# A change to a kernel

A Trainium2 kernel in Tile. Each change is traced through the code before it is run; then its result is given, and at the end why.

## The inputs

From the reference program:

~~~python
D_MODEL = 1024
BATCH = 1
SEQ = 1024
DEPTH = 1
MEM_LEN = 256
MIX_WIDTH = D_MODEL
GDN_HEADS = 4
GDN_HEAD_DIM = 128
GDN_WIDTH = GDN_HEADS * GDN_HEAD_DIM
CFM_WIDTH = MIX_WIDTH - GDN_WIDTH
GDN_SHORT_CONV = 4
CHUNK = 64
CFM_KERNEL = 31
XATTN_HEADS = 4
XATTN_HEAD_DIM = D_MODEL // XATTN_HEADS
D_FF = 2816
FFN_CONV = 3
EPS = 1e-6
IN_COLS = 4 * GDN_WIDTH + 2 * GDN_HEADS + 2 * CFM_WIDTH
kernel_name = "hybrid_gdn_conformer_xattn_convffn"
_drawn_inputs = setup_inputs
def setup_inputs(seed: int = 0) -> dict:
    key = jax.random.key(seed)
    ks = jax.random.split(key, 24)
    f32 = jnp.float32
    def nrm(k, shape, scale):
        return jax.random.normal(k, shape, f32) * scale
    x = nrm(ks[0], (BATCH, SEQ, D_MODEL), 1.0)
    mem = nrm(ks[1], (BATCH, MEM_LEN, D_MODEL), 1.0)
    norm_g = 1.0 + nrm(ks[2], (DEPTH, 6, D_MODEL), 0.05)
    w_in = nrm(ks[3], (DEPTH, D_MODEL, IN_COLS), D_MODEL ** -0.5)
    gdn_conv_w = nrm(ks[4], (DEPTH, GDN_SHORT_CONV, 3 * GDN_WIDTH), GDN_SHORT_CONV ** -0.5)
    gdn_a_log = jnp.log(jax.random.uniform(ks[5], (DEPTH, GDN_HEADS), f32, 1.0, 16.0))
    dt = jnp.exp(jax.random.uniform(ks[6], (DEPTH, GDN_HEADS), f32,
                                    math.log(1e-3), math.log(1e-1)))
    gdn_dt_bias = dt + jnp.log(-jnp.expm1(-dt))
    gdn_norm_g = 1.0 + nrm(ks[7], (DEPTH, GDN_HEAD_DIM), 0.05)
    cfm_dw_w = nrm(ks[8], (DEPTH, CFM_KERNEL, CFM_WIDTH), CFM_KERNEL ** -0.5)
    cfm_dw_b = nrm(ks[9], (DEPTH, CFM_WIDTH), 0.02)
    cfm_ln_g = 1.0 + nrm(ks[10], (DEPTH, CFM_WIDTH), 0.05)
    cfm_ln_b = nrm(ks[11], (DEPTH, CFM_WIDTH), 0.02)
    w_out = nrm(ks[12], (DEPTH, MIX_WIDTH, D_MODEL), MIX_WIDTH ** -0.5)
    mem_norm_g = 1.0 + nrm(ks[13], (DEPTH, D_MODEL), 0.05)
    xa_w_q = nrm(ks[14], (DEPTH, D_MODEL, D_MODEL), D_MODEL ** -0.5)
    xa_w_kv = nrm(ks[15], (DEPTH, D_MODEL, 2 * D_MODEL), D_MODEL ** -0.5)
    xa_w_o = nrm(ks[16], (DEPTH, D_MODEL, D_MODEL), D_MODEL ** -0.5)
    ffn_w_up = nrm(ks[17], (DEPTH, D_MODEL, 2 * D_FF), D_MODEL ** -0.5)
    ffn_conv_w = nrm(ks[18], (DEPTH, FFN_CONV, 2 * D_FF), FFN_CONV ** -0.5)
    ffn_conv_b = nrm(ks[19], (DEPTH, 2 * D_FF), 0.02)
    ffn_w_down = nrm(ks[20], (DEPTH, D_FF, D_MODEL), D_FF ** -0.5)
    return {"x": x, "mem": mem, "norm_g": norm_g, "w_in": w_in, "gdn_conv_w": gdn_conv_w,
            "gdn_a_log": gdn_a_log, "gdn_dt_bias": gdn_dt_bias, "gdn_norm_g": gdn_norm_g,
            "cfm_dw_w": cfm_dw_w, "cfm_dw_b": cfm_dw_b, "cfm_ln_g": cfm_ln_g, "cfm_ln_b": cfm_ln_b,
            "w_out": w_out, "mem_norm_g": mem_norm_g, "xa_w_q": xa_w_q, "xa_w_kv": xa_w_kv,
            "xa_w_o": xa_w_o, "ffn_w_up": ffn_w_up, "ffn_conv_w": ffn_conv_w,
            "ffn_conv_b": ffn_conv_b, "ffn_w_down": ffn_w_down}
def setup_inputs(seed=0):
    import zlib
    import numpy as np
    out = dict(_drawn_inputs(seed))
    spreads = {}
    factors = {'cfm_ln_b': 4.841, 'ffn_conv_b': 4.067}
    for name, (base, spread) in spreads.items():
        noise = np.random.default_rng([zlib.crc32(name.encode()), seed]).standard_normal(out[name].shape)
        drawn = base * np.exp(spread * noise) if base else spread * noise
        out[name] = __import__('jax').numpy.asarray(drawn.astype(out[name].dtype))
    for name, factor in factors.items():
        out[name] = (out[name] * factor).astype(out[name].dtype)
    return out
~~~

## The kernel

This version passes the check below. Parts that the changes do not touch are left out, as marked.

~~~python
from collections import deque
from contextlib import ExitStack
import concourse.bass as bass
import concourse.tile as tile
from concourse import mybir
from concourse._compat import with_exitstack
F32 = mybir.dt.float32
F32R = mybir.dt.float32r
I32 = mybir.dt.int32
AF = mybir.ActivationFunctionType
ALU = mybir.AluOpType
AX = mybir.AxisListType
PSUM = bass.MemoryType.PSUM
DRAM = bass.MemoryType.DRAM
P = 128
T = 1024
D = 1024
KT = 8
M = 256
H = 4
NC = 8
NFF = 22
EPS = 1e-6
O_CONV = 0
O_DW = O_CONV + 12 * 4
O_DB = O_DW + 4 * 31
O_LG = O_DB + 4
O_LB = O_LG + 4
O_FW = O_LB + 4
O_FB = O_FW + 44 * 3
O_GN = O_FB + 44
O_G2 = O_GN + 1
O_GM = O_G2 + 8
O_AL = O_GM + 8
O_DT = O_AL + 4
NPAR = O_DT + 4
C_ID = 0
C_TRI = 128
# ... lines 39 to 45 stand in the diff
    ctx: ExitStack,
    tc: tile.TileContext,
    x, mem, memt, gains, params, cst, w_in, w_ab, w_kv, w_qt, w_o, w_out, w_up, w_down, out,
):
    nc = tc.nc
    act, dve, pe, sync = nc.scalar, nc.vector, nc.tensor, nc.sync
    def pool(name, bufs=1, side=None, space=None):
        kw = {} if space is DRAM else {"reuse_waits": "tile"}
        if side is not None:
            kw["side"] = side
        if space is not None:
# ... lines 57 to 63 stand in the diff
    mix_d = dram.tile([P, H, T], F32, name="mix_d")
    cv_d = dram.tile([P, 4, T], F32, name="cv_d")
    gc_d = dram.tile([NC * H, P], F32, name="gc_d")
    u_d = dram.tile([H, 4, NC, B, B], F32, name="u_d")
    x_d = dram.tile([H, 4, NC, B, B], F32, name="x_d")
    h1_d = dram.tile([NC, P, D], F32, name="h1_d")
    h2_d = dram.tile([NC, P, D], F32, name="h2_d")
    const = ctx.enter_context(pool("const"))
    wpool = ctx.enter_context(pool("wpool"))
    par = const.tile([P, NPAR], F32, name="par")
    ident = const.tile([P, P], F32, name="ident")
    eps = const.tile([P, 1], F32, name="eps")
    nc.gpsimd.memset(eps, EPS)
    psum_es = [ExitStack()]
    psum_pool = [None]
    def set_psum(**tags):
        psum_es[0].close()
        psum_es[0] = ExitStack()
        psum_pool[0] = (psum_es[0].enter_context(pool("ps", space=PSUM)), tags)
    def psum(tag, name):
        p, tags = psum_pool[0]
        return p.tile([P, 512], F32, tag=tag, name=name, bufs=tags[tag])
    def small(n, name, bufs=2, dtype=F32):
        return const.tile([P, n], dtype, tag=f"sm_{name}", name=name, bufs=bufs)
    def row_gain(i, pool):
        g = pool.tile([P, D], F32, tag="gb", name=f"gb{i}", bufs=1)
        sync.dma_start(out=g, in_=gains[i:i + 1, :].to_broadcast([P, D]))
        return g
    def split(w, raw, gain=None):
        if gain is None:
            act.activation(w[:, 0], raw, AF.Copy)
            dve.tensor_tensor(w[:, 1], raw, w[:, 0], op=ALU.subtract)
        else:
            act.activation(w[:, 0], raw, AF.Identity, scale=gain)
            dve.scalar_tensor_tensor(out=w[:, 1], in0=raw, scalar=gain, in1=w[:, 0],
# ... lines 99 to 110 stand in the diff
            nm, src, gain, extra = specs[w_next[0]]
            if extra and wx_pool[0] is None:
                break
# ... lines 114 to 122 stand in the diff
        return w_ready[name]
    for j in range(8):
# ... lines 125 to 154 stand in the diff
        dve.tensor_scalar(y, a.bitcast(I32), 1, None, op0=ALU.logical_shift_right)
        dve.tensor_scalar(y, y, -1.0, float(0x5F3759DF), op0=ALU.mult, op1=ALU.add)
        yf = y.bitcast(F32)
        for _ in range(3):
            dve.scalar_tensor_tensor(out=u, in0=yf, scalar=-0.5, in1=yf, op0=ALU.mult, op1=ALU.mult)
            dve.tensor_tensor(u, u, a, op=ALU.mult)
            dve.scalar_tensor_tensor(out=yf, in0=u, scalar=1.5, in1=yf, op0=ALU.add, op1=ALU.mult)
        return yf
    def sqrt_r(ssq, n, name, d=D):
        a = small(n, f"{name}_a")
        y = small(n, f"{name}_y")
        u = small(n, f"{name}_u")
        act.activation(y, ssq, AF.Sqrt, scale=1.0 / d, bias=eps)
        dve.tensor_scalar(a, ssq, -0.5 / d, -0.5 * EPS, op0=ALU.mult, op1=ALU.add)
        dve.reciprocal(y, y)
        dve.scalar_tensor_tensor(out=u, in0=y, scalar=a, in1=y, op0=ALU.mult, op1=ALU.mult)
        dve.scalar_tensor_tensor(out=y, in0=u, scalar=1.5, in1=y, op0=ALU.add, op1=ALU.mult)
        return y
    def rms_r(ssq, n, name, d=D):
        a = small(n, f"{name}_a")
        dve.tensor_scalar(a, ssq, 1.0 / d, EPS, op0=ALU.mult, op1=ALU.add)
        return rsqrt(a, n, name)
    def transpose_split(src, hi, lo, name):
        for q in range(2):
            tp = psum("g", f"tp_{name}_{q}")
            for i in range(4):
                k = 4 * q + i
                pe.transpose(out=tp[:, i * P:(i + 1) * P], in_=src[:, k * P:(k + 1) * P], identity=ident)
            v = tp.rearrange("p (k t) -> p k t", k=4)
            act.activation(hi(q), v, AF.Copy)
            dve.tensor_tensor(lo(q), v, hi(q), op=ALU.subtract)
# ... lines 186 to 189 left out
    bg = deque()
    def run_bg(n):
        for _ in range(min(n, len(bg))):
            bg.popleft()()
    HS = (slice(0, 512), slice(512, 1024))
    set_psum(mm=4, g=4)
    kqv_es = ExitStack()
    kqv = kqv_es.enter_context(pool("kqv"))
    def kqv_tile(shape, name, dtype=F32):
        return kqv.tile(shape, dtype, tag="kqv", name=name, bufs=6)
    m1 = ExitStack()
    xp = m1.enter_context(pool("xp"))
    xT = [xp.tile([P, KT, T], F32R, name=f"xT{i}") for i in range(2)]
    def mem_lhs(raw_of, tile_of):
        res = []
        for q in range(2):
            raw = raw_of(q)
            sync.dma_start(out=raw, in_=memt[:, 4 * q:4 * q + 4])
            w = tile_of([P, 2, 4, M], f"memT{q}_{len(w_ready)}", F32R)
            for k in range(4):
                g = par[:, O_GM + 4 * q + k:O_GM + 4 * q + k + 1]
                act.activation(w[:, 0, k], raw[:, k], AF.Identity, scale=g)
                dve.scalar_tensor_tensor(out=w[:, 1, k], in0=raw[:, k], scalar=g, in1=w[:, 0, k],
                                         op0=ALU.mult, op1=ALU.subtract)
            res.append(w)
        return res
    def kv_tile(j, memT):
        w = weight(f"kv{j}")
        o = psum("mm", f"kv_ps{j}")[:, :M]
        for k in range(KT):
# ... lines 220 to 233 stand in the diff
    nc.scalar.dma_start(out=par, in_=params)
    mraw = kqv_tile([P, KT, M], "mraw")
    memT = mem_lhs(lambda q: mraw[:, 4 * q:4 * q + 4], kqv_tile)
    weight("kv0", ahead=1)
    nc.scalar.dma_start(out=ident, in_=cst[:, C_ID:C_ID + P])
    t1es = ExitStack()
    t1 = t1es.enter_context(pool("t1a"))
    def row_ssq(src, name):
        xr = t1.tile([P, D], F32, tag="xr", name=f"xr_{name}", bufs=4)
        nc.scalar.dma_start(out=xr, in_=src)
        sq = t1.tile([P, D], F32, tag="sq", name=f"sq_{name}", bufs=1)
        ssq = small(1, "ssq0")
        act.activation(sq, xr, AF.Square, accum_out=ssq)
        return xr, sqrt_r(ssq, 1, "r0")
    g0 = row_gain(0, t1)
    def x_tile(t):
        s = slice(t * P, (t + 1) * P)
# ... lines 251 to 254 left out
    mr = kqv_tile([P, 4, M], "mr")
    rmb, ra, ru = (mr[:, i] for i in range(3))
    ones = mr[:, 3, 0:P]
    nc.gpsimd.memset(ones, 1.0)
    rp = psum("g", "rp")[:, 0:M]
    for q in range(2):
        sq = t1.tile([P, 4, M], F32, tag="sq", name=f"sq_m{q}", bufs=1)
# ... lines 262 to 264 left out
    act.activation(rmb, rp, AF.Sqrt, scale=1.0 / D, bias=eps)
    dve.tensor_scalar(ra, rp, -0.5 / D, -0.5 * EPS, op0=ALU.mult, op1=ALU.add)
    dve.reciprocal(rmb, rmb)
    dve.tensor_tensor(ru, rmb, rmb, op=ALU.mult)
    dve.tensor_tensor(ru, ru, ra, op=ALU.mult)
    dve.scalar_tensor_tensor(out=rmb, in0=ru, scalar=1.5, in1=rmb, op0=ALU.add, op1=ALU.mult)
    x_tile(0)()
    kv_tile(0, memT)
    x_tile(1)()
    kv_tile(1, memT)
    x_tile(2)()
    kv_tile(2, memT)
    x_tile(3)()
    x_tile(4)()
    kv_tile(3, memT)
    x_tile(5)()
    x_tile(6)()
    kv_tile(4, memT)
    x_tile(7)()
    kv_tile(5, memT)
    kv_tile(6, memT)
    kv_tile(7, memT)
    rm = const.tile([P, 2], F32, name="rm")
    rp = psum("g", "rmt")
    for t in range(2):
        pe.transpose(out=rp[:, t * P:(t + 1) * P], in_=rmb[:, t * P:(t + 1) * P], identity=ident)
        dve.tensor_copy(rm[:, t:t + 1], rp[:, t * P:t * P + 1])
    t1es.close()
    t1 = m1.enter_context(pool("t1b"))
    gsc = const.tile([P, 11, NC, H], F32, name="gsc")
    A_, B_, GC, EG, EGN, EDL, EL, BP, QE, NK, EDB = (gsc[:, i] for i in range(11))
    flat = lambda ap: ap.rearrange("p c h -> p (c h)")
    def u_tile(shape, name):
        return t1.tile(list(shape), F32, tag="u", name=name, bufs=2)
# ... lines 299 to 352 left out
        dve.tensor_tensor(EDL, glv, GC, op=ALU.subtract)
# ... lines 354 to 376 left out
    def glu_conv(i):
# ... lines 378 to 383 left out
        act.activation(ca, sg, AF.Identity, scale=par[:, wb + 30:wb + 31], bias=par[:, O_DB + i:O_DB + i + 1])
        def tap(d):
            dve.scalar_tensor_tensor(out=ca[:, d:], in0=sg[:, :T - d], scalar=par[:, wb + 30 - d:wb + 31 - d],
                                     in1=ca[:, d:], op0=ALU.mult, op1=ALU.add)
            if d == 30:
                nc.scalar.dma_start(out=cv_d[:, i], in_=ca)
        bg.extend([lambda d=d: tap(d) for d in range(1, 31)])
# ... lines 391 to 396 left out
    kq = []
    vt = [None, None]
    ssk = small(32, "ssk", bufs=1).rearrange("p (h c) -> p h c", h=H)
    ssq_q = small(32, "ssqq", bufs=1).rearrange("p (h c) -> p h c", h=H)
    def conv_silu(j, dst):
        o = proj(j)
        u = u_tile((P, T), f"u{j}")
        for n in range(2):
            act.activation(u[:, HS[n]], o[n], AF.Copy)
        w = lambda n: par[:, O_CONV + 4 * j + n:O_CONV + 4 * j + n + 1]
        act.activation(dst, u, AF.Identity, scale=w(3))
        for d in range(1, 4):
            dve.scalar_tensor_tensor(out=dst[:, d:], in0=u[:, :T - d], scalar=w(3 - d), in1=dst[:, d:],
                                     op0=ALU.mult, op1=ALU.add)
        act.activation(dst, dst, AF.Silu)
    def token_ssq(src, dst, name):
        for q in range(2):
            tp = psum("g", f"ss_{name}_{q}")
            for i in range(4):
                c = 4 * q + i
                pe.transpose(out=tp[:, i * P:(i + 1) * P], in_=src[:, c * P:(c + 1) * P], identity=ident)
# ... lines 418 to 421 left out
    def key_scalars(h):
        ke = small(8, "ke")
        dve.tensor_scalar(ke, ssk[:, h], EPS, None, op0=ALU.add)
# ... lines 425 to 427 left out
        dve.tensor_tensor(BP[:, :, h], ke, B_[:, :, h], op=ALU.mult)
        dve.tensor_tensor(EDB[:, :, h], EDL[:, :, h], BP[:, :, h], op=ALU.mult)
        dve.tensor_scalar(QE[:, :, h], ssq_q[:, h], EPS, P * EPS, op0=ALU.add, op1=ALU.mult)
    def v_rows(h, vf):
        v = vt[h // 2][:, h % 2]
        for q in range(2):
            tp = psum("g", f"vT{h}_{q}")
            for i in range(4):
                c = 4 * q + i
                pe.transpose(out=tp[:, i * P:(i + 1) * P], in_=vf[:, c * P:(c + 1) * P], identity=ident)
            dve.tensor_tensor(v[:, 4 * q:4 * q + 4], tp.rearrange("p (c d) -> p c d", c=4),
                              NK[:, 4 * q:4 * q + 4, h:h + 1].to_broadcast([P, 4, P]), op=ALU.mult)
    pend = []
    def flush(keep=0):
        while len(pend) > keep:
            pend.pop(0)()
    vfs = {}
# ... lines 445 to 475 stand in the diff
    def a_head(h, ksp):
        ws = [weight(f"q{2 * h + d}", ahead=1 if h < 3 else 0) for d in range(2)]
        for q in range(4):
            st = wpool.tile([P, 2, M], F32, tag="st", name=f"as{h}_{q}", bufs=2)
            o = psum("mm", f"a{h}_{q}")
            for i2 in range(2):
                it = 2 * q + i2
                for d in range(2):
                    kk = ksp[h // 2]
                    dt_ = (2 * h + d) % 4
                    c = slice(it * P, (it + 1) * P)
                    mm3(o[:, i2 * M:(i2 + 1) * M], ws[d][:, 0, c], ws[d][:, 1, c], kk[:, 0, dt_], kk[:, 1, dt_],
# ... lines 488 to 494 stand in the diff
                st = wpool.tile([P, 512], F32, tag="st", name=f"vs{h}_{mt}_{n}", bufs=2)
                o = psum("mm", f"vw{h}_{mt}_{n}")
                for d in range(2):
                    vv = vsp[h // 2]
                    dt_ = (2 * h + d) % 4
                    c = slice(mt * P, (mt + 1) * P)
# ... lines 501 to 513 stand in the diff
    attn = [ip.tile([P, NC, P], F32, name=f"attn{h}") for h in range(H)]
    G = [ip.tile([P, NC, P], F32, name=f"G{h}") for h in range(H)]
# ... lines 516 to 600 stand in the diff
        cs = slice(4 * q, 4 * q + 4)
        a, b = slice(0, 64), slice(64, 128)
        half = lambda ap: ap[a, 0:256].rearrange("p (c i) -> p c i", c=4)
        R, Pm = {}, {}
        def s1(h):
            rt = psum("g", f"rt{h}_{q}")
            for i in range(4):
                pe.transpose(out=rt[:, i * P:(i + 1) * P], in_=G[h][:, 4 * q + i], identity=ident)
            R[h] = t2b.tile([P, 4, P], F32, tag="R", name=f"R{h}_{q}", bufs=3)
            act.activation(R[h], v4(rt), AF.Copy)
            pm = psum("g", f"pm{h}_{q}")
            for i in range(4):
                pe.matmul(pm[:, i * P:(i + 1) * P], lhsT=Mt[h][:, 4 * q + i], rhs=G[h][:, 4 * q + i],
                          start=True, stop=True)
            Pm[h] = t2b.tile([P, 4, P], F32, tag="Pm", name=f"Pm{h}_{q}", bufs=3)
            dve.tensor_tensor(Pm[h], v4(pm), b4(mask), op=ALU.mult)
        def s2(h):
            zz = psum("g", f"zz{h}_{q}")
            for i in range(4):
                pe.matmul(zz[:, i * P:(i + 1) * P], lhsT=R[h][:, i], rhs=Pm[h][:, i], start=True, stop=True)
            dve.tensor_tensor(G[h][:, cs], G[h][:, cs], v4(zz), op=ALU.add)
        def s3(h):
            pm = psum("g", f"pn{h}_{q}")
            for i in range(4):
                pe.transpose(out=pm[a, 256 + i * 64:256 + (i + 1) * 64], in_=G[h][a, 4 * q + i, a],
                             identity=ident[a, a])
            for i in range(4):
                pe.matmul(pm[a, i * 64:(i + 1) * 64], lhsT=Mt[h][b, 4 * q + i, a], rhs=G[h][b, 4 * q + i, b],
                          start=True, stop=True)
            act.activation(R[h][a, :, a], pm[a, 256:512].rearrange("p (c i) -> p c i", c=4), AF.Copy)
            act.activation(Pm[h][a, :, a], half(pm), AF.Copy)
        def s4(h):
            zz = psum("g", f"zn{h}_{q}")
            for i in range(4):
                pe.matmul(zz[a, i * 64:(i + 1) * 64], lhsT=R[h][a, i, a], rhs=Pm[h][a, i, a], start=True, stop=True)
            act.activation(G[h][a, cs, b], half(zz), AF.Copy)
# ... lines 637 to 643 left out
    def step(c):
        s = slice(c * P, (c + 1) * P)
# ... lines 646 to 648 left out
        O = sc.tile([P, H, P], F32, tag="O", name=f"O{c}", bufs=6)
        Os.append(O)
        kd = sc.tile([P, H, P], F32, tag="kd", name=f"kd{c}", bufs=2)
        if c < NC - 1:
            kt = psum("s", f"kt{c}")
            for h in range(H):
                pe.transpose(out=kt[:, h * P:(h + 1) * P], in_=kq[h][:, 0, s], identity=ident)
            for h in range(H):
                act.activation(kd[:, h], kt[:, h * P:(h + 1) * P], AF.Identity, scale=EDB[:, c, h:h + 1])
        rr, yy, sps = {}, {}, {}
        for g in range(2):
            if c > 0:
                ks = psum("s", f"ks{c}_{g}")
                for i in range(2):
                    pe.matmul(ks[:, i * P:(i + 1) * P], lhsT=kq[2 * g + i][:, 0, s], rhs=S[g][:, i],
                              start=True, stop=True)
                r_ = sc.tile([P, 2, P], F32, tag="r", name=f"r{c}_{g}", bufs=3)
                for i in range(2):
                    h = 2 * g + i
                    dve.scalar_tensor_tensor(out=r_[:, i], in0=ks[:, i * P:(i + 1) * P], scalar=EGN[:, c, h:h + 1],
                                             in1=vt[g][:, i, c], op0=ALU.mult, op1=ALU.add)
# ... lines 670 to 672 left out
        for g in range(2):
            yp = psum("s", f"yp{c}_{g}")
            for i in range(2):
                pe.matmul(yp[:, i * P:(i + 1) * P], lhsT=G[2 * g + i][:, c], rhs=rr[g][:, i], start=True, stop=True)
            yy[g] = sc.tile([P, 2, P], F32, tag="y", name=f"y{c}_{g}", bufs=3)
            dve.tensor_copy(yy[g], yp[:, 0:256].rearrange("p (i d) -> p i d", i=2))
        for g in range(2):
            y = yy[g]
            if c < NC - 1:
                sp = psum("s", f"sp{c}_{g}")
                for i in range(2):
                    pe.matmul(sp[:, i * P:(i + 1) * P], lhsT=kd[:, 2 * g + i], rhs=y[:, i], start=True, stop=True)
            op = psum("s", f"op{c}_{g}")
            for i in range(2):
                h = 2 * g + i
                if c > 0:
                    pe.matmul(op[:, i * P:(i + 1) * P], lhsT=kq[h][:, 1, s], rhs=S[g][:, i], start=True, stop=False)
                pe.matmul(op[:, i * P:(i + 1) * P], lhsT=attn[h][:, c], rhs=y[:, i], start=c == 0, stop=True)
            if c < NC - 1:
                for i in range(2):
# ... lines 693 to 695 left out
                    else:
                        dve.scalar_tensor_tensor(out=S[g][:, i], in0=S[g][:, i], scalar=EL[:, c, h:h + 1],
                                                 in1=sp[:, i * P:(i + 1) * P], op0=ALU.mult, op1=ALU.add)
            act.activation(O[:, 2 * g:2 * g + 2], op[:, 0:256].rearrange("p (i d) -> p i d", i=2), AF.Copy)
            for i in range(2):
                h = 2 * g + i
                jk = const.tile([P, P], F32, tag="junk", name=f"jo{c}_{h}", bufs=2)
                act.activation(jk, op[:, i * P:(i + 1) * P], AF.Square,
                               accum_out=so[0][:, (c % 4) * 4 + h:(c % 4) * 4 + h + 1])
    def finish(c):
        O4 = list(Os)
        hs = slice((c - 3) * P, (c + 1) * P)
        fa = small(16, "fa")
        dve.scalar_tensor_tensor(out=fa, in0=so[0], scalar=1.0 / P,
                                 in1=QE[:, c - 3:c + 1].rearrange("p c h -> p (c h)"), op0=ALU.mult, op1=ALU.add)
        f = rsqrt(fa, 16, "f")
        fv = f.rearrange("p (c h o) -> p c h o", c=4, o=1)
        for i in range(4):
            dve.tensor_tensor(O4[i], O4[i], fv[:, i].to_broadcast([P, H, P]), op=ALU.mult)
        def out_heads():
            for h in range(H):
                gate = sc.tile([P, 512], F32, tag="gate", name=f"gate{c}_{h}", bufs=2)
                sync.dma_start(out=gate, in_=gate_d[:, h, hs])
                tp = psum("g", f"oT{c}_{h}")
                for i in range(4):
                    pe.transpose(out=tp[:, i * P:(i + 1) * P], in_=O4[i][:, h], identity=ident)
                dve.scalar_tensor_tensor(out=gate, in0=tp, scalar=par[:, O_GN:O_GN + 1], in1=gate,
# ... lines 723 to 746 stand in the diff
    gbp = ctx.enter_context(pool("gbp"))
# ... lines 748 to 754 stand in the diff
        return wx.tile([P, D], F32, tag="wk", name=name, bufs=4)
    def token_mm(at, pre, name):
        o = [psum("mm", f"{name}_{n}") for n in range(2)]
        ws = [weight(f"{pre}{k}", ahead=0) for k in range(KT)]
        for n in range(2):
            for k in range(KT):
                mm3(o[n], at[:, 0, k], at[:, 1, k], ws[k][:, 0, HS[n]], ws[k][:, 1, HS[n]], k == 0, k == KT - 1)
        return o
    def post_norm(o, gb, y, res, rfn):
        ss = small(2, "pn_ss")
        for n in range(2):
            act.activation(y[:, HS[n]], o[n], AF.Square, accum_out=ss[:, n:n + 1])
        s1 = small(1, "pn_s1")
        dve.tensor_tensor(s1, ss[:, 0:1], ss[:, 1:2], op=ALU.add)
# ... lines 769 to 772 left out
        dve.tensor_tensor(y, y, res, op=ALU.add)
    g1 = row_gain(1, gbp)
    sc2 = const.tile([P, NC], F32, name="sc2")
    hT, pT = [], []
    def prep(t):
        ts = slice(t * P, (t + 1) * P)
        mr = raw_tile((P, KT, P), f"mx{t}")
# ... lines 780 to 783 left out
        tp = psum("g", f"lnT{t}")
        for i in range(4):
            pe.transpose(out=tp[:, i * P:(i + 1) * P], in_=mr[:, 4 + i], identity=ident)
# ... lines 787 to 791 left out
        dve.tensor_scalar(va, mv[:, 1:2], EPS, None, op0=ALU.add)
# ... lines 793 to 797 left out
        def back():
            mxt = a_tile([P, 2, KT, P], f"mxt{t}")
            act.activation(mxt[:, 0, 0:4], mr[:, 0:4], AF.Copy)
            dve.tensor_tensor(mxt[:, 1, 0:4], mr[:, 0:4], mxt[:, 0, 0:4], op=ALU.subtract)
            tb = psum("g", f"lnB{t}")
            for i in range(4):
                pe.transpose(out=tb[:, i * P:(i + 1) * P], in_=cn[:, i], identity=ident)
            for i in range(4):
                act.activation(cn[:, i], tb[:, i * P:(i + 1) * P], AF.Silu,
                               scale=par[:, O_LG + i:O_LG + i + 1], bias=par[:, O_LB + i:O_LB + i + 1])
            act.activation(mxt[:, 0, 4:8], cn, AF.Copy)
            dve.tensor_tensor(mxt[:, 1, 4:8], cn, mxt[:, 0, 4:8], op=ALU.subtract)
            return mxt, xr
        return back
    def to_lhs(lst, src, name):
        def f():
            ht = a_tile([P, 2, KT, P], name)
# ... lines 815 to 863 left out
    for t in range(NC):
# ... lines 865 to 871 left out
        if t % 4 == 0:
            for i in range(2):
                for q in range(2):
                    nm = f"x3_{hf}_{i}_{q}"
                    x3[hf][i].append(x8.tile([P, 4, 512], F32R, tag="x8", name=nm, bufs=4) if hf == 0
                                     else a_tile([P, 4, 512], nm))
# ... lines 878 to 886 left out
        s = slice((t % 4) * P, (t % 4 + 1) * P)
        pend.append(lambda hr=hr, hf=hf, s=s, t=t: transpose_split(
# ... lines 889 to 891 left out
    def up_half(j, o, i):
        w = weight(f"up{j}", ahead=2)
        for k in range(KT):
            c = slice(k * P, (k + 1) * P)
            mm3(o, w[:, 0, c], w[:, 1, c], x3[i][0][k // 4][:, k % 4], x3[i][1][k // 4][:, k % 4],
                k == 0, k == KT - 1)
    def conv3(j, o, ua):
        u, a = ua[:, 0], ua[:, 1]
        for n in range(2):
            act.activation(u[:, HS[n]], o[n], AF.Copy)
        fw = lambda n: par[:, O_FW + 3 * j + n:O_FW + 3 * j + n + 1]
        act.activation(a, u, AF.Identity, scale=fw(2), bias=par[:, O_FB + j:O_FB + j + 1])
        for d in range(1, 3):
            dve.scalar_tensor_tensor(out=a[:, d:], in0=u[:, :T - d], scalar=fw(2 - d), in1=a[:, d:],
                                     op0=ALU.mult, op1=ALU.add)
        return a
    def mid_tile(j, after_a=None):
        os_ = {}
        if pend:
            os_ = {(jj, i): psum("mm", f"up{jj}_{i}") for i in range(2) for jj in (j, j + NFF)}
            for jj in (j, j + NFF):
                up_half(jj, os_[jj, 0], 0)
            flush()
            for jj in (j, j + NFF):
                up_half(jj, os_[jj, 1], 1)
        res = []
        for n, jj in enumerate((j, j + NFF)):
            ua = a_tile([P, 2, T], f"ua{jj}", F32)
            for i in range(2):
                if (jj, i) not in os_:
                    os_[jj, i] = psum("mm", f"up{jj}_{i}")
# ... lines 923 to 925 left out
                after_a()
        a, b = res
        act.activation(a, a, AF.Silu)
        dve.tensor_tensor(a, a, b, op=ALU.mult)
        md = a_tile([P, 2, T], f"md{j}")
        split(md, a)
        return md
    g5 = None
    down = None
    for gi_, (j0, n_) in enumerate(GROUPS):
        first, last = gi_ == 0, gi_ == len(GROUPS) - 1
        mids = []
        for i in range(n_):
# ... lines 939 to 944 stand in the diff
        def down(j0=j0, n_=n_, mids=mids, first=first, last=last):
            wd = [weight(f"dn{j0 + i}", ahead=0) for i in range(n_)]
            for t in range(NC):
                s = slice(t * P, (t + 1) * P)
                if last:
                    ss = small(2, "ss5")
                    fin = [a_tile([P, 2, 512], f"fin{t}_{n}", F32) for n in range(2)]
                    for n in range(2):
                        sync.dma_start(out=fin[n][:, 1], in_=h2_d[t][:, HS[n]])
                for n in range(2):
                    o = psum("g", f"dn{j0}_{t}_{n}")
                    for i in range(n_):
                        mm3(o, mids[i][:, 0, s], mids[i][:, 1, s], wd[i][:, 0, HS[n]], wd[i][:, 1, HS[n]],
                            i == 0, i == n_ - 1)
                    if first:
                        act.activation(yacc[t][:, HS[n]], o, AF.Copy)
                    else:
                        dve.tensor_tensor(yacc[t][:, HS[n]], yacc[t][:, HS[n]], o, op=ALU.add)
# ... lines 963 to 966 left out
                if last:
                    s1 = small(1, "s5")
                    dve.tensor_tensor(s1, ss[:, 0:1], ss[:, 1:2], op=ALU.add)
                    r = sqrt_r(s1, 1, "r5")
                    for n in range(2):
                        dve.scalar_tensor_tensor(out=fin[n][:, 0], in0=yacc[t][:, HS[n]], scalar=r, in1=fin[n][:, 1],
                                                 op0=ALU.mult, op1=ALU.add)
                        (sync, nc.scalar)[n].dma_start(out=out[s, HS[n]], in_=fin[n][:, 0])
    down()
    psum_es[0].close()
def _consts():
# ... lines 978 to 980 left out
    a, b = i[:, None] // B, i[None, :] // B
    parts.append((a % 2 == 0) & (b == a + 1))
    return np.concatenate([np.asarray(p, np.float32) for p in parts], axis=1)
def _layout(inp):
    import numpy as np
    f = {k: np.asarray(v) for k, v in inp.items()}
    def cols(w):
        n = w.shape[1] // P
        return np.ascontiguousarray(w.reshape(KT, P, n, P).transpose(2, 1, 0, 3)).reshape(n, P, D)
    def chan(w):
        k, c = w.shape
# ... lines 992 to 996 left out
    a["mem"] = f["mem"][0]
    a["memt"] = f["mem"][0].T.reshape(KT, P, M).transpose(1, 0, 2)
# ... lines 999 to 1027 left out
~~~

## The check

Each version is built for the chip and then run in the instruction-level simulator with its race detector on. The run must end, and the outputs must be finite and agree with the reference within bounds. A version can fail by a data race, a semaphore race, a deadlock, NaN or inf, wrong values, a read of memory that it has not written, or a refusal by the build. The simulator fills memory that was never written with NaN and refuses most reads of bytes that still belong to an earlier tile. Tile gives a tile its slot at its first write; tiles of one tag take their slots in the order in which the code first writes them, while other ready work may be reordered; a deadlock over slots is found when the kernel is built.

## Change 1, to the kernel above

~~~diff
--- before.py
+++ after.py
@@ -39,7 +39,7 @@
 C_CAP = 256
 C_MASK = 384
 B = 32
-BG = 6
+TILE_ROOM = 10.2
 GROUPS = [(j, 2) for j in range(0, 18, 2)] + [(18, 4)]
 @with_exitstack
 def hybrid_layer(
@@ -57,7 +57,9 @@
             kw["space"] = space
         return tc.tile_pool(name=name, bufs=bufs, **kw)
     dram = ctx.enter_context(pool("dram", space=DRAM))
-    kv_d = dram.tile([P, 16, M], F32, name="kv_d")
+    kv_d = dram.tile([P, 8, M], F32, name="kv_d")
+    attn_d = dram.tile([H, P, NC, P], F32, name="attn_d")
+    mt_d = dram.tile([H, P, NC, P], F32, name="mt_d")
     a_d = dram.tile([KT, P, D], F32, name="a_d")
     vw_d = dram.tile([KT, P, D], F32, name="vw_d")
     gate_d = dram.tile([P, H, T], F32, name="gate_d")
@@ -99,12 +101,13 @@
                                      op0=ALU.mult, op1=ALU.subtract)
     def raw_tile(shape, name):
         return wpool.tile(list(shape), F32, tag="raw", name=f"raw_{name}", bufs=2)
-    wx_pool = [None]
+    wx_pool, wx_bufs = [None], [2]
     specs, spec_at, w_ready = [], {}, {}
     def plan(name, src, gain=None, extra=False):
         spec_at[name] = len(specs)
         specs.append((name, src, gain, extra))
     w_next = [0]
+    WB = 4
     def weight(name, ahead=2):
         last = spec_at[name] + ahead
         while w_next[0] <= min(last, len(specs) - 1):
@@ -114,9 +117,9 @@
             raw = raw_tile((P, D), nm)
             sync.dma_start(out=raw, in_=src)
             if extra:
-                w = wx_pool[0].tile([P, 2, D], F32R, tag="wx", name=f"w_{nm}", bufs=2)
+                w = wx_pool[0].tile([P, 2, D], F32R, tag="wx", name=f"w_{nm}", bufs=wx_bufs[0])
             else:
-                w = wpool.tile([P, 2, D], F32R, tag="w", name=f"w_{nm}", bufs=6)
+                w = wpool.tile([P, 2, D], F32R, tag="w", name=f"w_{nm}", bufs=WB)
             split(w, raw, gain)
             w_ready[nm] = w
             w_next[0] += 1
@@ -125,30 +128,30 @@
         plan(f"kv{j}", w_kv[j])
     cfm = lambda i: [("b", i), ("a", i)]
     qkv = lambda h: [("k", h), ("q", h), ("v", h)]
-    in_order = (cfm(0) + [("g", i) for i in range(4)] + cfm(1) + qkv(0) + cfm(2) + qkv(1) + cfm(3)
-                + qkv(2) + qkv(3))
+    in_order = cfm(0) + cfm(1) + qkv(0) + qkv(1) + cfm(2) + qkv(2) + qkv(3) + cfm(3) + [("g", i) for i in range(4)]
     col = {"q": 0, "k": 4, "v": 8, "g": 12, "a": 16, "b": 20}
     for kind, i in in_order:
         j = col[kind] + i
         plan(f"in{j}", w_in[j])
+    for k in range(KT):
+        plan(f"q{k}", w_qt[k], extra=k % 2 == 1)
     for j in range(8, 16):
-        plan(f"kv{j}", w_kv[j])
+        plan(f"kv{j}", w_kv[j], extra=True)
     for k in range(KT):
-        plan(f"q{k}", w_qt[k])
+        plan(f"o{k}", w_o[k], extra=k % 2 == 1)
     for k in range(KT):
-        plan(f"o{k}", w_o[k])
+        plan(f"wo{k}", w_out[k], extra=k >= 4)
     for k in range(KT):
-        plan(f"wo{k}", w_out[k], extra=k >= 6)
+        plan(f"wa{k}", a_d[k], gain=par[:, O_G2 + k:O_G2 + k + 1], extra=k >= 4)
     for k in range(KT):
-        plan(f"wa{k}", a_d[k], gain=par[:, O_G2 + k:O_G2 + k + 1], extra=k >= 6)
-    for k in range(KT):
-        plan(f"wv{k}", vw_d[k], extra=k >= 6)
+        plan(f"wv{k}", vw_d[k], extra=k >= 4)
+    n_ = 0
     for g0_, gn_ in GROUPS:
-        for j in range(g0_, g0_ + gn_):
-            plan(f"up{j}", w_up[j])
-            plan(f"up{j + NFF}", w_up[j + NFF])
-        for j in range(g0_, g0_ + gn_):
-            plan(f"dn{j}", w_down[j])
+        for pre, js in (("up", [j + o for j in range(g0_, g0_ + gn_) for o in (0, NFF)]),
+                        ("dn", range(g0_, g0_ + gn_))):
+            for j in js:
+                plan(f"{pre}{j}", (w_up if pre == "up" else w_down)[j], extra=n_ % 3 == 2)
+                n_ += 1
     def rsqrt(a, n, name):
         y = small(n, f"{name}_y", dtype=I32)
         u = small(n, f"{name}_u")
@@ -220,14 +223,17 @@
             c = slice(k * P, (k + 1) * P)
             xm = memT[k // 4]
             mm3(o, w[:, 0, c], w[:, 1, c], xm[:, 0, k % 4], xm[:, 1, k % 4], k == 0, k == KT - 1)
+        if j >= 8:
+            v = vsp[(j - 8) // 4]
+            act.activation(v[:, 0, j % 4], o, AF.Copy)
+            dve.tensor_tensor(v[:, 1, j % 4], o, v[:, 0, j % 4], op=ALU.subtract)
+            return
         if j % 2 == 0:
             kvs[0] = wpool.tile([P, 2, M], F32, tag="st", name=f"kvs{j}", bufs=2)
-        if j < 8:
-            dve.tensor_tensor(kvs[0][:, j % 2], o, rmb, op=ALU.mult)
-        else:
-            act.activation(kvs[0][:, j % 2], o, AF.Copy)
+        dve.tensor_tensor(kvs[0][:, j % 2], o, rmb, op=ALU.mult)
         if j % 2 == 1:
             nc.scalar.dma_start(out=kv_d[:, j - 1:j + 1], in_=kvs[0])
+    vsp = []
     kvs = [None]
     warm = small(1, "warm", bufs=1)
     act.activation(warm, eps, AF.Sqrt)
@@ -445,31 +451,112 @@
     def key(h):
         kq.append(kqv_tile([P, 2, T], f"kq{h}"))
         conv_silu(4 + h, kq[h][:, 0])
-        flush(1)
         pend.append(lambda: token_ssq(kq[h][:, 0], ssk[:, h], f"k{h}"))
     def query(h):
         conv_silu(h, kq[h][:, 1])
-        flush(1)
         pend.append(lambda: token_ssq(kq[h][:, 1], ssq_q[:, h], f"q{h}"))
     def value(h):
         vf = u_tile((P, T), f"vf{h}")
         conv_silu(8 + h, vf)
-        flush(1)
         if h % 2 == 0:
             vt[h // 2] = kqv_tile([P, 2, NC, P], f"vt{h // 2}")
         pend.append(lambda: (key_scalars(h), v_rows(h, vf)))
+    cap = t1.tile([P, P], F32, name="cap")
+    sync.dma_start(out=cap, in_=cst[:, C_CAP:C_CAP + P])
+    gcv = gc_d.rearrange("(c h) t -> h c t", h=H)
+    b4 = lambda ap: ap.rearrange("p (o i) -> p o i", o=1).to_broadcast([P, 4, P])
+    v4 = lambda ap: ap.rearrange("p (c i) -> p c i", c=4)
+    def big(tag, name):
+        return t1.tile([P, NC, P], F32, tag=tag, name=name, bufs=1)
+    def piece(name):
+        return t1.tile([P, 4, P], F32, tag="pc", name=name, bufs=3)
+    def intra(h):
+        dec, eg, U = big("dec", f"dec{h}"), big("eg", f"eg{h}"), big("U", f"U{h}")
+        sync.dma_start(out=dec, in_=gcv[h:h + 1].to_broadcast([P, NC, P]))
+        act.activation(eg, dec, AF.Exp)
+        for c in range(NC):
+            dve.scalar_tensor_tensor(out=dec[:, c], in0=dec[:, c], scalar=GC[:, c, h:h + 1], in1=cap,
+                                     op0=ALU.subtract, op1=ALU.min)
+        act.activation(dec, dec, AF.Exp)
+        dve.tensor_tensor(dec, dec, BP[:, :, h:h + 1].to_broadcast([P, NC, P]), op=ALU.mult)
+        kf, qf = kq[h][:, 0], kq[h][:, 1]
+        for q in range(2):
+            cs = slice(4 * q, 4 * q + 4)
+            kk = psum("g", f"kk{h}_{q}")
+            kqp = psum("g", f"kqp{h}_{q}")
+            for i in range(4):
+                s = slice((4 * q + i) * P, (4 * q + i + 1) * P)
+                o = slice(i * P, (i + 1) * P)
+                pe.matmul(kk[:, o], lhsT=kf[:, s], rhs=kf[:, s], start=True, stop=True)
+            for i in range(4):
+                s = slice((4 * q + i) * P, (4 * q + i + 1) * P)
+                o = slice(i * P, (i + 1) * P)
+                pe.matmul(kqp[:, o], lhsT=kf[:, s], rhs=qf[:, s], start=True, stop=True)
+            dve.scalar_tensor_tensor(out=U[:, cs], in0=v4(kk), scalar=-1.0, in1=dec[:, cs],
+                                     op0=ALU.mult, op1=ALU.mult)
+            at = piece(f"at{h}_{q}")
+            dve.tensor_tensor(at, v4(kqp), dec[:, cs], op=ALU.mult)
+            nc.scalar.dma_start(out=attn_d[h, :, cs], in_=at)
+        for b in range(4):
+            bs = slice(b * B, (b + 1) * B)
+            sync.dma_start(out=u_d[h, b].rearrange("c j i -> j c i"), in_=U[bs, :, bs])
+        for q in range(2):
+            cs = slice(4 * q, 4 * q + 4)
+            mt = psum("g", f"mt{h}_{q}")
+            for i in range(4):
+                pe.transpose(out=mt[:, i * P:(i + 1) * P], in_=U[:, 4 * q + i], identity=ident)
+            ms = piece(f"ms{h}_{q}")
+            act.activation(ms, v4(mt), AF.Copy)
+            nc.scalar.dma_start(out=mt_d[h, :, cs], in_=ms)
+        dve.tensor_tensor(qf, qf, eg.rearrange("p c i -> p (c i)"), op=ALU.mult)
+    def base_inverse():
+        bi = big("dec", "bi").rearrange("p c (j i) -> p (c j) i", i=B)
+        bx = big("eg", "bx").rearrange("p c (j i) -> p (c j) i", i=B)
+        bt = piece("bt").rearrange("p c i -> p (c i)")
+        bxf = bx.rearrange("p j i -> p (j i)")
+        nc.gpsimd.memset(bx, 0.0)
+        nc.gpsimd.memset(bxf[:, 0:B * B:B + 1], 1.0)
+        sync.dma_start(out=bi, in_=u_d.rearrange("h b c j i -> (h b c) j i"))
+        dve.tensor_copy(bx[:, 0:B - 1, B - 1:B], bi[:, 0:B - 1, B - 1:B])
+        for k in range(B - 2, 0, -1):
+            n = B - k
+            t_ = bt[:, 0:k * n].rearrange("p (j i) -> p j i", j=k)
+            dve.tensor_tensor(t_, bi[:, 0:k, k:k + 1].to_broadcast([P, k, n]),
+                              bx[:, k:k + 1, k:B].to_broadcast([P, k, n]), op=ALU.mult)
+            dve.tensor_tensor(bx[:, 0:k, k:B], bx[:, 0:k, k:B], t_, op=ALU.add)
+        sync.dma_start(out=x_d.rearrange("h b c j i -> (h b c) j i"), in_=bx)
     kinds = {"q": query, "k": key, "v": value, "g": gate, "a": glu_conv, "b": glu_gate}
+    cost = {"q": 4.6, "k": 4.6, "v": 8.0, "g": 1.2, "a": 2.4, "b": 1.2}
+    todo = {}
+    room = 0.0
     for n, (kind, i) in enumerate(in_order):
+        before = len(pend)
         kinds[kind](i)
-        run_bg(BG)
+        flush(len(pend) - before)
+        room += TILE_ROOM - cost[kind]
+        if kind == "v":
+            todo[n + 2] = lambda h=i: intra(h)
+        if n in todo:
+            todo[n]()
+            room -= 7.0
         if n == 1:
             logits()
-    def kv_split(half):
+            room -= 5.0
+        if kind == "g" and i == 1:
+            base_inverse()
+        while bg and room > 0:
+            run_bg(1)
+            room -= 1.13
+        room = min(room, 5.0)
+    run_bg(1000)
+    flush()
+    m1.close()
+    def kv_split():
         res = []
         for q in range(2):
-            raw = raw_tile((P, 4, M), f"kvr{half}_{q}")
-            sync.dma_start(out=raw, in_=kv_d[:, 8 * half + 4 * q:8 * half + 4 * q + 4])
-            w = wpool.tile([P, 2, 4, M], F32R, tag="w", name=f"kvw{half}_{q}", bufs=6)
+            raw = raw_tile((P, 4, M), f"kvr{q}")
+            sync.dma_start(out=raw, in_=kv_d[:, 4 * q:4 * q + 4])
+            w = wpool.tile([P, 2, 4, M], F32R, tag="w", name=f"kvw{q}", bufs=WB)
             split(w, raw)
             res.append(w)
         return res
@@ -488,7 +575,7 @@
                         d == 0, d == 1)
             act.activation(st, o.rearrange("p (i m) -> p i m", i=2), AF.Copy)
             nc.scalar.dma_start(out=a_d[2 * q:2 * q + 2, :, h * M:(h + 1) * M].rearrange("i p m -> p i m"), in_=st)
-    def vw_head(h, vsp):
+    def vw_head(h):
         ws = [weight(f"o{2 * h + d}", ahead=1) for d in range(2)]
         for mt in range(2):
             for n in range(2):
@@ -501,13 +588,6 @@
                     mm3(o, vv[:, 0, dt_, c], vv[:, 1, dt_, c], ws[d][:, 0, HS[n]], ws[d][:, 1, HS[n]], d == 0, d == 1)
                 act.activation(st, o, AF.Identity, scale=rm[:, mt:mt + 1])
                 nc.scalar.dma_start(out=vw_d[2 * h + mt, :, HS[n]], in_=st)
-    run_bg(1000)
-    w_tile = lambda shape, name, dtype: wpool.tile(shape, dtype, tag="w", name=name, bufs=6)
-    memT = mem_lhs(lambda q: raw_tile((P, 4, M), f"mem{q}"), w_tile)
-    for j in range(8, 11):
-        kv_tile(j, memT)
-    flush()
-    m1.close()
     set_psum(mm=2, g=3, s=3)
     gi = ExitStack()
     ip = gi.enter_context(pool("ip"))
@@ -516,85 +596,20 @@
     t2b = gi.enter_context(pool("t2b"))
     Mt = [t2b.tile([P, NC, P], F32, name=f"M{h}") for h in range(H)]
     mask = t2b.tile([P, P], F32, name="mask")
-    sync.dma_start(out=mask, in_=cst[:, C_MASK:C_MASK + P])
-    t2es = ExitStack()
-    t2 = t2es.enter_context(pool("t2a"))
-    cap = t2.tile([P, P], F32, name="cap")
-    sync.dma_start(out=cap, in_=cst[:, C_CAP:C_CAP + P])
-    gcv = gc_d.rearrange("(c h) t -> h c t", h=H)
-    b4 = lambda ap: ap.rearrange("p (o i) -> p o i", o=1).to_broadcast([P, 4, P])
-    v4 = lambda ap: ap.rearrange("p (c i) -> p c i", c=4)
-    def t2_tile(tag, name, bufs=2):
-        return t2.tile([P, NC, P], F32, tag=tag, name=name, bufs=bufs)
     for h in range(H):
         nc.gpsimd.memset(G[h], 0.0)
-    def decay(h):
-        dec = t2_tile("dec", f"dec{h}")
-        sync.dma_start(out=dec, in_=gcv[h:h + 1].to_broadcast([P, NC, P]))
-        eg = t2_tile("eg", f"eg{h}", bufs=1)
-        act.activation(eg, dec, AF.Exp)
-        for c in range(NC):
-            dve.scalar_tensor_tensor(out=dec[:, c], in0=dec[:, c], scalar=GC[:, c, h:h + 1], in1=cap,
-                                     op0=ALU.subtract, op1=ALU.min)
-        act.activation(dec, dec, AF.Exp)
-        dve.tensor_tensor(dec, dec, BP[:, :, h:h + 1].to_broadcast([P, NC, P]), op=ALU.mult)
-        return dec, eg
-    def intra(h, dec, eg):
-        kf, qf = kq[h][:, 0], kq[h][:, 1]
-        U = t2_tile("U", f"U{h}")
-        for q in range(2):
-            cs = slice(4 * q, 4 * q + 4)
-            kk = psum("g", f"kk{h}_{q}")
-            kqp = psum("g", f"kqp{h}_{q}")
-            for i in range(4):
-                s = slice((4 * q + i) * P, (4 * q + i + 1) * P)
-                o = slice(i * P, (i + 1) * P)
-                pe.matmul(kk[:, o], lhsT=kf[:, s], rhs=kf[:, s], start=True, stop=True)
-            for i in range(4):
-                s = slice((4 * q + i) * P, (4 * q + i + 1) * P)
-                o = slice(i * P, (i + 1) * P)
-                pe.matmul(kqp[:, o], lhsT=kf[:, s], rhs=qf[:, s], start=True, stop=True)
-            dve.scalar_tensor_tensor(out=U[:, cs], in0=v4(kk), scalar=-1.0, in1=dec[:, cs],
-                                     op0=ALU.mult, op1=ALU.mult)
-            dve.tensor_tensor(attn[h][:, cs], v4(kqp), dec[:, cs], op=ALU.mult)
+    for h in range(H):
+        eng = sync if h % 2 else nc.scalar
+        eng.dma_start(out=Mt[h], in_=mt_d[h])
         for b in range(4):
             bs = slice(b * B, (b + 1) * B)
-            sync.dma_start(out=u_d[h, b].rearrange("c j i -> j c i"), in_=U[bs, :, bs])
-        for q in range(2):
-            cs = slice(4 * q, 4 * q + 4)
-            mt = psum("s", f"mt{h}_{q}")
-            for i in range(4):
-                pe.transpose(out=mt[:, i * P:(i + 1) * P], in_=U[:, 4 * q + i], identity=ident)
-            act.activation(Mt[h][:, cs], v4(mt), AF.Copy)
-        dve.tensor_tensor(qf, qf, eg.rearrange("p c i -> p (c i)"), op=ALU.mult)
+            eng.dma_start(out=G[h][bs, :, bs], in_=x_d[h, b].rearrange("c j i -> j c i"))
+        if h == 0:
+            sync.dma_start(out=mask, in_=cst[:, C_MASK:C_MASK + P])
     for h in range(H):
-        intra(h, *decay(h))
-        kv_tile(11 + h, memT)
-    kv_tile(15, memT)
-    bi = t2.tile([P, B, B], F32, tag="dec", name="bi", bufs=2)
-    bx = t2.tile([P, B, B], F32, tag="dec", name="bx", bufs=2)
-    bt = t2.tile([P, B // 2 * B // 2], F32, name="bt")
-    bxf = bx.rearrange("p j i -> p (j i)")
-    nc.gpsimd.memset(bx, 0.0)
-    nc.gpsimd.memset(bxf[:, 0:B * B:B + 1], 1.0)
-    sync.dma_start(out=bi, in_=u_d.rearrange("h b c j i -> (h b c) j i"))
-    dve.tensor_copy(bx[:, 0:B - 1, B - 1:B], bi[:, 0:B - 1, B - 1:B])
-    for k in range(B - 2, 0, -1):
-        n = B - k
-        t_ = bt[:, 0:k * n].rearrange("p (j i) -> p j i", j=k)
-        dve.tensor_tensor(t_, bi[:, 0:k, k:k + 1].to_broadcast([P, k, n]),
-                          bx[:, k:k + 1, k:B].to_broadcast([P, k, n]), op=ALU.mult)
-        dve.tensor_tensor(bx[:, 0:k, k:B], bx[:, 0:k, k:B], t_, op=ALU.add)
-    sync.dma_start(out=x_d.rearrange("h b c j i -> (h b c) j i"), in_=bx)
-    for h in range(H):
-        for b in range(4):
-            bs = slice(b * B, (b + 1) * B)
-            eng = sync if h % 2 else nc.scalar
-            eng.dma_start(out=G[h][bs, :, bs], in_=x_d[h, b].rearrange("c j i -> j c i"))
-    t2es.close()
-    ksp = kv_split(0)
-    for h in range(H):
-        a_head(h, ksp)
+        sync.dma_start(out=attn[h], in_=attn_d[h])
+    w2es = ExitStack()
+    wx_pool[0] = w2es.enter_context(pool("w2", side="right"))
     sces = ExitStack()
     sc = sces.enter_context(pool("sc", side="right"))
     def join(q):
@@ -723,24 +738,43 @@
                                          op0=ALU.mult, op1=ALU.mult)
                 nc.scalar.dma_start(out=mix_d[:, h, hs], in_=gate)
         return out_heads
+    w_tile = lambda shape, name, dtype: wpool.tile(shape, dtype, tag="w", name=name, bufs=WB)
     join(0)
     step(0)
-    vsp = kv_split(1)
-    vw_head(0, vsp)
+    ksp = kv_split()
+    a_head(0, ksp)
     join(1)
-    for c in range(1, 4):
-        step(c)
+    step(1)
+    a_head(1, ksp)
+    step(2)
+    a_head(2, ksp)
+    step(3)
     fo = finish(3)
-    vw_head(1, vsp)
+    a_head(3, ksp)
     step(4)
     fo()
-    for c in range(5, NC):
-        step(c)
+    memT = mem_lhs(lambda q: raw_tile((P, 4, M), f"mem{q}"), w_tile)
+    vsp.extend(w_tile([P, 2, 4, M], f"vsp{q}", F32R) for q in range(2))
+    kv_tile(8, memT)
+    kv_tile(9, memT)
+    step(5)
+    kv_tile(10, memT)
+    kv_tile(11, memT)
+    step(6)
+    kv_tile(12, memT)
+    kv_tile(13, memT)
+    step(7)
+    kv_tile(14, memT)
+    kv_tile(15, memT)
     fo = finish(7)
-    vw_head(2, vsp)
+    vw_head(0)
+    vw_head(1)
     fo()
-    vw_head(3, vsp)
+    vw_head(2)
+    vw_head(3)
     sces.close()
+    w2es.close()
+    wx_pool[0] = None
     gi.close()
     kqv_es.close()
     set_psum(mm=5, g=3)
@@ -748,7 +782,7 @@
     ap_ = ctx.enter_context(pool("ap"))
     wx_es = ExitStack()
     wx = wx_es.enter_context(pool("wx"))
-    wx_pool[0] = wx
+    wx_pool[0], wx_bufs[0] = wx, 4
     def a_tile(shape, name, dtype=F32R):
         return ap_.tile(shape, dtype, tag="a", name=name, bufs=9)
     def wk(name):
@@ -939,6 +973,7 @@
             mids.append(mid_tile(j0 + i, down if i == 0 else None))
             if first and i == 0:
                 wx_es.close()
+                wx_pool[0], wx_bufs[0] = ctx.enter_context(pool("w3")), 2
                 yp_ = ctx.enter_context(pool("yp"))
                 yacc = [yp_.tile([P, D], F32, name=f"yacc{t}") for t in range(NC)]
                 g5 = row_gain(5, gbp)
~~~

### Trace

1. The diff in order.
- `BG` goes; `TILE_ROOM` arrives.
- `kv_d` shrinks to 8 tiles; DRAM `attn_d`, `mt_d` appear.
- Tag "w" goes from 6 to `WB = 4`; "wx" gets `wx_bufs[0]` slots.
- `in_order` and the plan are reordered, with new `extra` flags.
- `kv_tile` for j >= 8 writes `vsp` directly.
- `intra` and `base_inverse` move into the projection loop, on `t1`.
- `kv_split`, `vw_head` lose arguments; the mem block moves.
- `Mt`, `attn`, `G` are reloaded from DRAM; pool "w2" opens on the right.
- The step order is new; "wx" gets 4 slots, then "w3" gets 2.

2. Loop order by hand. `in_order` gives b0,a0 at 0,1; b1,a1 at 2,3; k0,q0,v0 at 4,5,6; k1,q1,v1 at 7,8,9; cfm(2) at 10,11; qkv(2) at 12 to 14; qkv(3) at 15 to 17; cfm(3) at 18,19; gates 20 to 23. `todo[n + 2]` puts `intra` at 8, 11, 16 and 19. Is `BP[:, :, 0]` written by n=8? `flush(len(pend) - before)` keeps only new entries, so at n=7 the v0 entry runs `key_scalars(0)`. For head 3, v3 at 17 is flushed at 18, before 19. The scalars `GC`, `EDL` come from `logits()` at n=1.

3. Does `intra` scale `qf` before its squares are summed? The q0 entry is appended at 5 and flushed at 6; `dve.tensor_tensor(qf, qf, eg...)` is at 8. The order is right, also for head 3 (16, 17, 19).

4. `base_inverse()` runs at gate 1, n=21, after `intra(3)` at 19, so all of `u_d` is written first in code. `bi` is [P, 32, 32] from [P, 8, 128]. `bt` has 512 columns; `k * n` peaks at 16·16 = 256. `bx` is fully set by the memset before it goes to `x_d`. `dec`, `eg` have one slot; `dec3`, `eg3` have their last reads in `intra(3)`.

5. Conformer taps: room is 5.0 after n=0, 7.8 after `logits`, so about 7 taps run at n=1 and 8 at n=2. Taps of a0 are still queued when `glu_conv(1)` begins. Its tile buffering is left out. Whatever the count, the late taps need only their own `sg`, `ca`, which no later tile feeds, so a wait on a slot has no cycle. `run_bg(1000)` empties the queue before `m1.close()`.

6. New operands. `at` takes `v4(kqp)` from PSUM and `dec` from SBUF: one PSUM input. `ms` is an ACT read of PSUM. `v[:, 1, j % 4]` subtracts an SBUF operand from PSUM `o`. The PSUM page's limit of one PSUM tensor input per VectorE instruction, in the Trainium skill (PSUM — Partial Sum Buffer), is kept. No DMA touches PSUM; each piece goes through SBUF first.

7. Reloads. `attn_d[h, :, cs]` and `mt_d[h, :, cs]` are written for q=0,1, columns 0:4 and 4:8, so all 8 chunks exist. `G[h]` is memset, then its diagonal blocks come from `x_d`. The tiles are tracked objects, so read after write is ordered by generated waits.

8. V index: j=8..15 writes `vsp[(j - 8) // 4]`, slot `j % 4`. `vw_head` reads `vsp[h // 2]`, slot `(2 * h + d) % 4`. For h=3, d=1 this is tile 7, from j=15: `vsp[1]`, slot 3. V is still unscaled and `rm` is applied on eviction.

9. Slots of "w" in the recurrent part. q0 is prefetched by the last gate at most; q1 is `extra` with no pool, hence `break`. Then kvw0, kvw1, q2, q4, q6 follow: at most kvw0, kvw1 and two q. After `a_head(3)`: memT0, memT1, vsp0 (first written in tile 8), vsp1 (first written in tile 12), four in all. `weight("kv14")` reaches o0, a fifth. Does it wait in a cycle? It waits for memT, whose last readers are the matmuls of tile 15; those need kv15, written to "wx" earlier, and not o0. The raw tiles of o0 and o1 fill both raw slots only after kv15's raw. No cycle.

10. Slots of "wx" there: 2. `weight("kv8")` with ahead 2 writes kv8, kv9, kv10. kv10 waits for the matmuls of tile 8, written later in code but independent of kv10, and other ready work can go ahead. Middle trip: kv11 asks for kv13, which waits on kv11. Last trip: o1 waits on kv14's predecessor chain, then `vw_head(3)` prefetches wo0, non-extra. Nothing extra survives `w2es.close()`.

11. `w2` opens before `sc` on the right and closes after it: stacked correctly. Space: −16 KiB in "w", +16 KiB in w2, equal there. In the `t1` phase three big tiles (12 KiB), pieces (6 KiB) and `cap` (0.5 KiB) against −16 KiB: growth 2.5 KiB. The rest of `t1b` is left out, so the total cannot be formed.

12. Output part: wo0–3 in "w", wo4–7 in "wx" with 4 slots, 8 live, as 6+2 gave before. Same for wa, wv.

13. Feed-forward. n_ counts up0=0, up22=1, up1=2 (extra), up23=3, dn0=4, dn1=5 (extra). `mid_tile(0)` calls `weight("up0", ahead=2)`, so up1 gets a tile of `wx`, still open. Then `wx_es.close()` runs, and `mid_tile(1)` reads up1 from the closed pool. Who overwrites those bytes? The w3 tile dn1 is requested by `weight("up23")`, in code after both `up_half(1, ...)` halves; `yacc` is first written in `down`, within `mid_tile(2)`. So every read of up1 precedes in code each write that could land on it. Releases depend on all accessors of a tile, and pools carry `"reuse_waits": "tile"`, so a tile of w3 or yp that takes up1's bytes waits for up1's matmuls, which need neither w3 nor yp. No cycle and no stale bytes; whether the builder objects to the late read, no printed line says.

14. Last group: n_ starts at 54, dn18=62 and dn21=65 are extra, dn19, dn20 in "w": 2+2 live, within 4 and 2. In an ordinary group dn0, up2, up24, up25 fill "w", and dn1, up3 fill "wx"; dn3 waits for dn1, whose reader `down` is called inside `mid_tile(2)`. No cycle.

15. Weighing. No wrong index, unwritten read or slot cycle was found. The riskiest access is up1 read after `wx_es.close()`, closed by code order: `weight("up23")` comes after the halves of up1. The unsummed `t1b` is the second risk. The forecast is a pass, with real doubt at that late read.

Verdict before the run: it passes the check (chance of passing: 57 in 100).

### Result

The version passed the check.

## Why change 1 passed

A near version read memory that it had not written, or went out of bounds:

~~~text
RuntimeError: Attempt to read data for sbuf tensor gsc_642 (id: 92) accessed memory that's uninitialized
~~~

From that version to this one:

~~~diff
--- before.py
+++ after.py
@@ -452,14 +452,11 @@
         kq.append(kqv_tile([P, 2, T], f"kq{h}"))
         conv_silu(4 + h, kq[h][:, 0])
-        flush(1)
         pend.append(lambda: token_ssq(kq[h][:, 0], ssk[:, h], f"k{h}"))
     def query(h):
         conv_silu(h, kq[h][:, 1])
-        flush(1)
         pend.append(lambda: token_ssq(kq[h][:, 1], ssq_q[:, h], f"q{h}"))
     def value(h):
         vf = u_tile((P, T), f"vf{h}")
         conv_silu(8 + h, vf)
-        flush(1)
         if h % 2 == 0:
             vt[h // 2] = kqv_tile([P, 2, NC, P], f"vt{h // 2}")
@@ -534,6 +531,7 @@
     room = 0.0
     for n, (kind, i) in enumerate(in_order):
+        before = len(pend)
         kinds[kind](i)
-        flush(1)
+        flush(len(pend) - before)
         room += TILE_ROOM - cost[kind]
         if kind == "v":
~~~

The riskiest place is `intra(h)`, now inside the projection loop. It reads `BP[:, :, h:h + 1]`, a slice of `gsc`, which `key_scalars(h)` writes only when the queued `pend` entry of `value(h)` is flushed. Tile orders accesses by the code's order, so a read placed before the write gets no wait.

In this version `before = len(pend)` and `flush(len(pend) - before)` keep only entries added in the current trip. v1 is queued at n=9; the cfm tile at n=10 adds none, so `flush(0)` runs it, before `todo[11]` calls `intra(1)`. v3, queued at 17, runs at 18, before 19. v0 and v2 run at 7 and 15.

The near version's loop has `flush(1)`, which always keeps one entry. v0 still leaves at 7, when k1 is appended. v1 does not: cfm(2) at 10 and 11 appends nothing, so `key_scalars(1)` is still queued when `intra(1)` runs. The message names `gsc`; that the read was `BP` of head 1 is likely, since it does not name the slice.

The old kernel also used `flush(1)`, but a full `flush()` stood before every `intra`. The rule comes from the code and the message.

On a chip. No chip run of this version is shown, and a pass in the simulator leaves that open.

The trace in hindsight. Step 2 decided it: it asked whether `BP` is written before `intra`, and closed it with `flush(len(pend) - before)` for heads 0 and 3. Heads 1 and 2 were not walked; recounted, v1 is queued at 9, flushed at 10 and read at 11; v2 at 14, 15 and 16.

Step 5 rested on left-out tile lines of `glu_conv`, step 9 on the left-out `proj`, step 13 on left-out lines of `mid_tile`. The pass settles, for the build and simulator, the unsummed `t1b` space and the read of up1 after `wx_es.close()`.

To carry over. When a consumer moves into a loop that drains a deferred queue, walk every head through the real order: a flush that always keeps one entry leaves the producer queued wherever the next trips append nothing.
